# A change to a kernel

A Trainium2 kernel in Tile. Each change is traced through the code before it is run; then its result is given, and at the end why.

## The inputs

From the reference program:

~~~python
D_MODEL = 1024
BATCH = 1
SEQ = 512
DEPTH = 1
GRID_W = 64
CTX_LEN = 256
RWKV_HEADS = 8
RWKV_HEAD_DIM = 64
RWKV_WIDTH = RWKV_HEADS * RWKV_HEAD_DIM
DECAY_LORA = 64
ICLR_LORA = 64
GATE_LORA = 128
SGU_WIDTH = 512
SGU_GROUPS = 8
CHUNK = 128
N_EXPERTS = 32
TOP_K = 4
D_EXPERT = D_MODEL
SWIGLU_LIMIT = 7.0
SWIGLU_ALPHA = 1.702
ROW_BLOCK = 128
N_BRANCHES = 2
RMS_EPS = 1e-6
LN_EPS = 1e-5
GN_EPS = 64e-5
RWKV_SPLIT = (RWKV_WIDTH, RWKV_WIDTH, RWKV_WIDTH, DECAY_LORA, DECAY_LORA, ICLR_LORA, ICLR_LORA, GATE_LORA)
RWKV_COLS = 3 * RWKV_WIDTH + 2 * DECAY_LORA + 2 * ICLR_LORA + GATE_LORA
SGU_COLS = 2 * SGU_WIDTH
GATE_COLS = N_BRANCHES * D_MODEL
IN_COLS = RWKV_COLS + SGU_COLS + GATE_COLS
kernel_name = 'hybrid_rwkv7_chunksgu_moe_dit_layer'
_first_inputs = setup_inputs
_narrow_inputs = setup_inputs
~~~

The reference program's inputs, by name, type and shape:

~~~text
x: float32 [1, 512, 1024]
c: float32 [1, 1024]
ctx: float32 [1, 256, 1024]
c_ctx: float32 [1024]
w_ada: float32 [1, 1024, 6144]
b_ada: float32 [1, 6144]
norm1_g: float32 [1, 1024]
w_in: float32 [1, 1024, 4992]
shift_mu: float32 [1, 1920]
decay_w0: float32 [1, 2, 512]
decay_lora_b: float32 [1, 2, 64, 512]
iclr_a0: float32 [1, 2, 512]
iclr_lora_b: float32 [1, 2, 64, 512]
gate_lora_b: float32 [1, 128, 512]
k_k: float32 [1, 512]
k_a: float32 [1, 512]
r_k: float32 [1, 8, 64]
gn_w: float32 [1, 512]
gn_b: float32 [1, 512]
w_out_rwkv: float32 [1, 512, 1024]
sgu_ln_w: float32 [1, 512]
sgu_ln_b: float32 [1, 512]
sgu_w_spatial: float32 [1, 8, 128, 128]
sgu_b_spatial: float32 [1, 8, 128]
w_out_sgu: float32 [1, 512, 1024]
w_o: float32 [1, 1024, 1024]
norm2_g: float32 [1, 1024]
router_w: float32 [1, 1024, 32]
router_b: float32 [1, 32]
exp_w_gate: float32 [1, 32, 1024, 1024]
exp_b_gate: float32 [1, 32, 1024]
exp_w_up: float32 [1, 32, 1024, 1024]
exp_b_up: float32 [1, 32, 1024]
exp_w_down: float32 [1, 32, 1024, 1024]
exp_b_down: float32 [1, 32, 1024]
final_norm_g: float32 [1024]
~~~

## The kernel

This version passes the check below. Parts that the changes do not touch are left out, as marked.

~~~python
import math
from contextlib import ExitStack
import concourse.bass as bass
import concourse.tile as tile
from concourse import mybir
F32 = mybir.dt.float32
F32R = mybir.dt.float32r
BF = mybir.dt.bfloat16
I32 = mybir.dt.int32
U32 = mybir.dt.uint32
AF = mybir.ActivationFunctionType
OP = mybir.AluOpType
PSUM = bass.MemoryType.PSUM
DRAM = bass.MemoryType.DRAM
D = 1024
NCTX = 256
NLAT = 512
NT = NCTX + NLAT
NE = 32
ES = math.exp(-0.5)
FILLA = [2, 1, 1] * 16
UNIT = 6
NS0 = 8
TPOOL = 2
RAW = 6
# ... lines 26 to 32 stand in the diff
PRE, PRE1 = (5, 9, 12), (12, 13, 14)
S_END, S_AB, S_SUB, NSUB, S_BON = 14, 14, 17, 4, 16
C_TRI = 0
C_MSK = C_TRI + 260
C_MSKC = C_MSK + 256
C_BLK = C_MSKC + 64
C_HS = C_BLK + 128
C_M01 = C_HS + 160
C_TRIS = C_M01 + 2
NEARLY = C_TRIS + 128
C_IOTA = 0
# ... lines 44 to 50 stand in the diff
V_KK = V_MU + 15
V_KA = V_KK + 4
V_RK = V_KA + 4
V_GNW = V_RK + 4
V_GNB = V_GNW + 4
V_A0 = V_GNB + 4
NVEC = V_A0 + 8
def make_consts():
    import numpy as np
    c = np.zeros((128, NEARLY + NLATE), np.float32)
# ... lines 61 to 63 left out
    same = (p[:, None] // 64 == p[None, :] // 64)
# ... lines 65 to 90 left out
    l = c[:, NEARLY:]
    l[:, C_IOTA:C_IOTA + 128] = np.arange(128)
    l[:, C_IOTA1:C_IOTA1 + 128] = 1 + np.arange(128)
    c[:, C_TRIS:C_TRIS + 128] = p[:, None] < p[None, :]
    for i in range(4):
        l[:, C_TOK + 3 * i] = 128 * i
# ... lines 97 to 102 stand in the diff
            for j in range(0, 64, 32):
                hst[j + 2 * pr + h, 128 * pr + 64 * h:128 * pr + 64 * h + 64] = 1.0
    return c, hst, first
def layout(inp):
    import numpy as np
    g = {k: np.asarray(v) for k, v in inp.items()}
# ... lines 109 to 134 left out
    return bass.AP(tensor=ap1d.tensor, offset=ap1d.offset, ap=[[0, n]] + [list(x) for x in ap1d.ap])
class K:
    def __init__(self, tc, A, out):
        self.tc, self.nc, self.A, self.out = tc, tc.nc, A, out
# ... lines 139 to 141 left out
        mm(ps, aH, bH, start=first, stop=False)
        mm(ps, aL, bH, start=False, stop=False)
        return mm(ps, aH, bL, start=False, stop=last)
    def load(self, ap, shape, tag="raw", eng=None):
# ... lines 146 to 150 left out
    def split(self, raw, shape, pool_share=0.0):
        nc = self.nc
        n = shape[0] * shape[1]
        h = self.ring.tile([128, self.rn], F32R, name="wh")
        lo = self.ring.tile([128, self.rn], F32R, name="wl")
# ... lines 156 to 165 left out
    def consts(self):
        nc, A = self.nc, self.A
        cp = self.cpool
        self.late = cp.tile([128, NLATE], F32, name="late")
# ... lines 170 to 173 left out
        self.ident, self.sel2, self.selB, self.cls = first[:, 0:128], first[:, 128:130], first[0:44, 130:142], first[:, 142:148]
        self.eps = cp.tile([128, 6], F32, name="eps")
        for i, e in enumerate((1e-6, 1e-5, 64e-5, 1e-12, 7.0, 1.702 * 7.0)):
            nc.vector.memset(self.eps[:, i:i + 1], e)
    def ada_mm(self, n, ps):
        nc = self.nc
        nc.tensor.matmul(ps, self.sel4[:, n:n + 1].to_broadcast([44, 128]), self.bada, start=True, stop=False)
        for c in range(2):
            for h in range(2):
                raw = self.rB.tile([128, 1024], F32, name="raw").rearrange("p (a b) -> p a b", a=4)
                cs = slice(256 * c, 256 * c + 256)
# ... lines 185 to 213 left out
    def row_stats(self, x, pool, rs, n=1024):
        nc = self.nc
        junk = self.cH[:, 0:4, :].rearrange("p a b -> p (a b)")
        ss = pool.tile([128, 1], F32, name="ss")
        nc.scalar.activation(junk, x, AF.Square, accum_out=ss)
        sd = pool.tile([128, 1], F32, name="sd")
        nc.scalar.activation(sd, ss, AF.Sqrt, bias=self.eps[:, 0:1], scale=1.0 / n)
        nc.vector.reciprocal(rs, sd)
    def norm_in(self, tmp, x):
        nc = self.nc
        rs = tmp.tile([128, 1], F32, name="rs")
        self.row_stats(x, tmp, rs)
        nc.vector.tensor_scalar(x, x, rs, None, op0=OP.mult)
# ... lines 227 to 236 left out
        nc.scalar.activation(F, ps, AF.Copy, scale=mu(0))
# ... lines 238 to 247 left out
        nc.scalar.activation(F, ps, AF.Copy, scale=mu(0))
# ... lines 249 to 252 left out
        pl = self.ps.tile([128, 512], F32, name="acc")
        pc = self.ps.tile([128, 256], F32, name="b1") if ctx else None
# ... lines 255 to 265 left out
    def ada_row(self, j, tmp):
        nc = self.nc
        row = tmp.tile([1, 1024], F32, name="mrow", bufs=1)
        for h in range(2):
# ... lines 270 to 272 left out
            mH = tmp.tile([128, 512], F32R, name="mH", bufs=1)
# ... lines 274 to 277 left out
            pt = self.psK.tile([1, 512], F32, name="pt")
# ... lines 279 to 285 left out
    def start(self, pool, tmp, hcp):
        nc, A = self.nc, self.A
# ... lines 288 to 313 left out
        wa = [aload(2, 0, self.ring.tile([128, 2048], F32, name="wh").rearrange("p (a b) -> p a b", a=4))]
# ... lines 315 to 323 left out
        xT = tmp.tile([128, 8, NLAT], F32, name="xT", bufs=1)
# ... lines 325 to 351 left out
        ps = ada_tile("acc")
# ... lines 353 to 358 left out
        ps = ada_tile("acc")
# ... lines 360 to 368 left out
        H = self.ring.tile([128, 2048], F32R, name="wh").rearrange("p (a b) -> p a b", a=8)
        L = self.ring.tile([128, 2048], F32R, name="wl").rearrange("p (a b) -> p a b", a=8)
# ... lines 371 to 403 left out
        ps = ada_tile("acc")
# ... lines 405 to 412 left out
        ps = ada_tile("acc")
# ... lines 414 to 464 left out
    def proj_rwkv(self, pool, tmp):
        nc, A = self.nc, self.A
# ... lines 467 to 470 left out
        for dst, c0, m0, ctx in ((self.d_k, 512, 3, True), (self.d_v, 1024, 7, True), (self.d_r, 0, 11, False)):
            for c in range(2):
                raw = self.kraw if c0 == 512 and c == 0 else self.wload(w, 0, 8, c0 + 256 * c, 256)
# ... lines 474 to 530 left out
        nc, A = self.nc, self.A
# ... lines 532 to 546 left out
        self.P = {}
# ... lines 548 to 560 left out
        return bass.AP(tensor=x.tensor, offset=x.offset + t0, ap=[s[0], [t1 - t0, 2], [1, 256]])
    def pre_load(self, p):
        nc = self.nc
        W = self.W1
        G = self.P[p] = {}
        for n, src, bufs in (("k", self.d_k, 1), ("kk", self.d_kk, 1)):
# ... lines 567 to 570 left out
        cs = slice(128 * p, 128 * p + 128)
        A = self.A
# ... lines 573 to 582 left out
    def pre(self, p, sb):
        nc = self.nc
        W = self.W1
# ... lines 586 to 598 left out
        nc.scalar.activation(sg, sg, AF.Tanh, scale=0.5)
# ... lines 600 to 616 left out
        for d in range(2):
# ... lines 618 to 622 left out
            E = W.tile([128, 4, 65], F32, name="EIE")
# ... lines 624 to 685 left out
    def solve_sub(self, p, j0, j1):
# ... lines 687 to 689 left out
        if j0 == 0:
            M = G["M"] = W.tile([128, 32, 32], F32, name="Mu")
            T = G["T"] = W.tile([128, 32, 32], F32, name="Tu")
# ... lines 693 to 695 left out
        M, T = G["M"], G["T"]
# ... lines 697 to 702 left out
    def solve_join(self, p, half):
        nc = self.nc
        W = self.W1
        G = self.P[p]
        TT = self.TT[p % 2]
        if half == 0:
            T = G["T"]
# ... lines 710 to 734 left out
    def chain_prep(self, p, i):
        nc = self.nc
        W = self.W2
# ... lines 738 to 746 left out
        pt = self.psC.tile([128, 4, 128], F32, name="prep")
# ... lines 748 to 776 left out
    def chain(self, p, i):
        nc = self.nc
        W = self.W2
# ... lines 780 to 797 left out
        up = self.psC.tile([128, 2, 64], F32, name="ch", bufs=2)
# ... lines 799 to 836 left out
    def readout(self, p):
        nc = self.nc
        W = self.W2
# ... lines 840 to 844 left out
        ps = self.psR.tile([128, 512], F32, name="pre", bufs=2)
        nc.tensor.matmul(ps, blk, y, start=True, stop=True)
# ... lines 847 to 849 left out
        ps = self.psR.tile([128, 512], F32, name="pre", bufs=2)
        nc.tensor.matmul(ps, blk, sq, start=True, stop=True)
        nc.scalar.activation(sq, ps, AF.Sqrt, bias=self.eps[:, 2:3], scale=1.0 / 64)
# ... lines 853 to 891 left out
    def sgu(self, pool, tmp, step):
        nc, A = self.nc, self.A
        sb = A["sgu_b_spatial"]
        z = tmp.tile([128, 4, 512], F32, name="z")
        for c in range(4):
# ... lines 897 to 900 left out
            pt = self.ps.tile([128, 4, 128], F32, name="b1")
# ... lines 902 to 916 left out
        for i in range(4):
# ... lines 918 to 923 left out
            rs = tmp.tile([128, 1], F32, name="lrs", bufs=2)
# ... lines 925 to 937 left out
            ps = self.ps.tile([128, 4, 128], F32, name="acc")
# ... lines 939 to 957 left out
                ps = self.ps.tile([128, 512], F32, name="acc")
# ... lines 959 to 968 left out
        ps = self.psC.tile([128, 512], F32, name="fill")
# ... lines 970 to 980 left out
        nc.scalar.activation(g, ps, AF.Tanh, scale=0.5)
# ... lines 982 to 996 left out
    def merge_load(self, pool):
# ... lines 998 to 1004 left out
        for c in range(4):
            cs = slice(256 * c, 256 * c + 256)
# ... lines 1007 to 1020 left out
    def merge(self, keep):
        nc = self.nc
        self.mH = keep.tile([128, 8, 512], F32R, name="mH")
        acc = {}
        def part(o, k0, k1):
            if o not in acc:
                acc[o] = self.ps.tile([128, 512], F32, name="acc", bufs=6)
# ... lines 1028 to 1045 left out
    def wo_load(self, c):
        w = self.A["w_o"].rearrange("(k p) c -> p k c", p=128)
        cs = slice(256 * c, 256 * c + 256)
        H = self.mbW.tile([128, 8, 256], F32R, name="wh", bufs=4)
        L = self.mbW.tile([128, 8, 256], F32R, name="wh", bufs=4)
# ... lines 1051 to 1058 left out
    def project_out(self, c, H, L, tiles=range(4)):
        nc = self.nc
        cs = slice(256 * c, 256 * c + 256)
        for i in tiles:
            ps = self.ps.tile([128, 256], F32, name="acc", bufs=6)
# ... lines 1064 to 1071 left out
    def route_load(self, tmp, pool):
        nc, A = self.nc, self.A
# ... lines 1074 to 1081 left out
        self.oh = pool.tile([128, 4, 4, 32], F32, name="oh")
        self.mx = pool.tile([128, 4, 8], F32, name="mx")
        self.sel = tmp.tile([128, 4, 32], BF, name="sel")
        self.sums = tmp.tile([128, 3, 32], BF, name="sums")
# ... lines 1086 to 1088 left out
        self.tiles = {}
# ... lines 1090 to 1092 left out
        ps = self.ps.tile([128, 32], F32, name="acc", bufs=6)
# ... lines 1094 to 1096 left out
    def route_x(self, i, c0, c1):
        nc = self.nc
        tmp, g2 = self.rt[:2]
        if i not in self.tiles:
            self.tiles[i] = {"xg": tmp.tile([128, 1024], F32, name="xg", bufs=2), "ss": tmp.tile([128, 3], F32, name="ss", bufs=2), "n": 0}
        T = self.tiles[i]
        cs = slice(256 * c0, 256 * c1)
        x = self.xn[:, i, cs]
        nc.vector.tensor_mul(T["xg"][:, cs], x, g2[:, cs])
# ... lines 1106 to 1108 left out
    def route_T(self, i, c0, c1):
        nc = self.nc
        tmp, _, _, rw, _, _ = self.rt
        T = self.tiles[i]
# ... lines 1113 to 1115 left out
        pt = self.psN.tile([128, 4, 128], F32, name="b1")
# ... lines 1117 to 1119 left out
            nc.tensor.transpose(pt[:, j, :], T["xg"][:, 128 * k:128 * k + 128], self.ident)
# ... lines 1121 to 1124 left out
    def route_tile(self, i):
        nc = self.nc
        tmp, g2, sh2, rw, rb, _ = self.rt
        oh, sel = self.oh, self.sel
        iota = self.late[:, C_IOTA:C_IOTA + 128]
        T = self.tiles[i]
        ss, xg = T["ss"], T["xg"]
# ... lines 1132 to 1134 left out
        rs = tmp.tile([128, 1], F32, name="rs", bufs=2)
# ... lines 1136 to 1161 left out
    def route(self, tmp, pool):
        nc = self.nc
        oh, sel = self.oh, self.sel
        pp = self.ps.tile([128, 4, 32], F32, name="acc", bufs=6)
        with self.after(self.last_lg):
            nc.tensor.matmul(pp.rearrange("p a e -> p (a e)"), self.tri, sel.rearrange("p a e -> p (a e)"), start=True, stop=False)
            nc.tensor.matmul(pp[:, 1:].rearrange("p a e -> p (a e)"), self.ones, self.sums.rearrange("p a e -> p (a e)"), start=False, stop=True)
        self.pm1 = pool.tile([128, 4, 32], F32, name="pm1")
        nc.vector.scalar_tensor_tensor(self.pm1, pp, 1.0, sel, op0=OP.add, op1=OP.mult)
        self.pm = pool.tile([128, 4, 32], F32, name="pm")
        self.pos = pool.tile([128, 4, 32], F32, name="pos")
        nc.scalar.copy(self.pos, pp)
        self.tokb = pool.tile([128, 4, 3], BF, name="tokb")
        nc.vector.tensor_copy(self.tokb.rearrange("p a b -> p (a b)"), self.late[:, C_TOK:C_TOK + 12])
    def counts(self, pool):
        nc = self.nc
        nc.vector.tensor_scalar_add(self.pm, self.pm1, -1.0)
        pc = self.ps.tile([128, 32], F32, name="b1")
        ch = self.moe.tile([128, 4, 32], BF, name="ch")
        nc.vector.tensor_scalar(ch, self.pm, 0.0, None, op0=OP.is_ge)
        for j in range(4):
            nc.tensor.matmul(pc, self.ones, ch[:, j, :], start=(j == 0), stop=(j == 3))
        mc = self.moe.tile([128, 1], F32, name="mc")
# ... lines 1185 to 1274 stand in the diff
            nc.vector.tensor_copy(w[:, :, j, :], w[:, :, 0, :])
        yield
# ... lines 1277 to 1292 stand in the diff
            return self.fetched.pop((e, n))
        t = self.mraw.tile([128, 2048], F32, name="raw", bufs=RAW)
        v = t.rearrange("p (a b) -> p a b", a=2)
        if n < 8:
            k = 2 * (n % 4)
            src = A["exp_w_up" if n >= 4 else "exp_w_gate"][e].rearrange("(p k) f -> p k f", k=8)[:, k:k + 2, :]
# ... lines 1299 to 1303 left out
    def expert_prefetch(self):
        self.fetched = {}
        f = {(0, n): self.expert_raw(0, n) for n in range(RAW)}
        self.fetched = f
    def after(self, ins):
        from contextlib import nullcontext
# ... lines 1310 to 1312 left out
        h = self.mbW.tile([128, 2048], F32R, name="wh", bufs=4)
# ... lines 1314 to 1318 left out
        lo = self.mraw.tile([128, 2048], F32R, name="wl", bufs=WLB)
        self.nc.vector.tensor_sub(lo, t, h)
        return h, lo
    def block(self, ps, xs, k0, w, first, last):
        mm = self.nc.tensor.matmul
        xH, xL = xs
        wh, wl = w
        for kk in range(2):
            for c in range(2):
                cs = slice(1024 * kk + 512 * c, 1024 * kk + 512 * c + 512)
                mm(ps[:, c, :], xH[:, k0 + kk, :], wh[:, cs], start=first and kk == 0, stop=False)
                mm(ps[:, c, :], xL[:, k0 + kk, :], wh[:, cs], start=False, stop=False)
        for kk in range(2):
            for c in range(2):
                cs = slice(1024 * kk + 512 * c, 1024 * kk + 512 * c + 512)
                mm(ps[:, c, :], xH[:, k0 + kk, :], wl[:, cs], start=False, stop=last and kk == 1)
    def x_tiles(self):
        return [self.moex.tile([128, 8, 128], F32R, name=n, bufs=XB) for n in ("xH", "xL")]
    def gather_x(self, p, xT):
        nc = self.nc
        oh = self.moex.tile([128, 4, 2, 128], F32R, name="xg", bufs=2)
        io = self.late[:, C_IOTA1:C_IOTA1 + 128].rearrange("p (a b s) -> p a b s", a=1, b=1).to_broadcast([128, 4, 2, 128])
        pm = self.pm1[:, :, 2 * p:2 * p + 2].rearrange("p i (e s) -> p i e s", s=1).to_broadcast([128, 4, 2, 128])
        nc.vector.tensor_tensor(oh, io, pm, op=OP.is_equal)
        x = [self.x_tiles() for _ in range(2)]
        for j in range(2):
            xT[2 * p + j] = x[j]
        yield
        for q in range(4):
            for hl, src in enumerate((self.mH, self.mL)):
                ps = self.ps.tile([128, 2, 2, 128], F32, name="b1")
                for c in range(2):
                    for i in range(4):
                        nc.tensor.matmul(ps[:, c].rearrange("p e s -> p (e s)"), src[:, 2 * q + c, 128 * i:128 * i + 128],
                                         oh[:, i].rearrange("p e s -> p (e s)"), start=(i == 0), stop=(i == 3))
                for e in range(2):
                    nc.scalar.copy(x[e][hl][:, 2 * q:2 * q + 2, :], ps[:, :, e, :])
# ... lines 1356 to 1362 stand in the diff
            return
        if q == 0:
            xT[e] = self.x_tiles()
        pt = self.ps.tile([128, 4, 128], F32, name="b1")
        for j in range(4):
            k = 4 * q + j
            nc.tensor.transpose(pt[:, j, :], self.xg[e][:, 128 * k:128 * k + 128], self.ident)
        ks = slice(4 * q, 4 * q + 4)
        xH, xL = xT[e]
        nc.scalar.copy(xH[:, ks, :], pt)
        nc.vector.tensor_sub(xL[:, ks, :], pt, xH[:, ks, :])
    def bias_mm(self, ps, e, w):
        for c in range(2):
            self.nc.tensor.matmul(ps[:, c, :], self.selE[:, w, e:e + 1].to_broadcast([128, 128]), self.bias[:, 512 * c:512 * c + 512], start=True, stop=False)
    def gate_sig(self, E):
        nc = self.nc
        g = E["gp"].rearrange("p a b -> p (a b)")
        sg = E["sg"] = self.moe.tile([128, 1024], F32, name="sg")
        nc.scalar.activation(sg, g, AF.Relu, scale=-1.0, bias=self.eps[:, 4:5])
        nc.scalar.activation(sg, sg, AF.Sigmoid, scale=-1.702, bias=self.eps[:, 5:6])
    def gate_mul(self, E):
        g = E["gp"].rearrange("p a b -> p (a b)")
        gg = E["gg"] = self.moe.tile([128, 1024], F32, name="gg")
        self.nc.vector.scalar_tensor_tensor(gg, g, 7.0, E["sg"], op0=OP.min, op1=OP.mult)
    def up_clamp(self, E):
        u = E["u"] = self.moe.tile([128, 1024], F32, name="sg")
        self.nc.vector.tensor_scalar(u, E["up"].rearrange("p a b -> p (a b)"), 7.0, -7.0, op0=OP.min, op1=OP.max)
        E["a"] = self.moe.tile([128, 8, 128], F32, name="am")
    def up_half(self, E, h):
        v4 = lambda x: x[:, 512 * h:512 * h + 512].rearrange("t (p k) -> t k p", k=4)
        self.nc.vector.scalar_tensor_tensor(E["a"][:, 4 * h:4 * h + 4, :], v4(E["u"]), 1.0, v4(E["gg"]), op0=OP.add, op1=OP.mult)
    def turn(self, E, h):
        nc = self.nc
        pt = self.ps.tile([128, 4, 128], F32, name="b1")
        for k in range(4):
            nc.tensor.transpose(pt[:, k, :], E["a"][:, 4 * h + k, :], self.ident)
        aH = self.moe.tile([128, 4, 128], F32R, name="aH", bufs=2)
        aL = self.moe.tile([128, 4, 128], F32R, name="aL", bufs=2)
        nc.scalar.copy(aH, pt)
# ... lines 1402 to 1411 stand in the diff
        for c in range(2):
            cs = slice(512 * c, 512 * c + 512)
            bl = tmp.tile([128, 512], F32, name="biasf", bufs=1)
            for q in range(4):
                n = ("exp_b_gate", "exp_b_up")[q // 2]
                nc.sync.dma_start(bl[32 * q:32 * q + 32, :], A[n][:, cs])
            hi = tmp.tile([128, 512], F32R, name="biash", bufs=1)
            nc.scalar.copy(hi, bl)
            for q in range(2):
                nc.scalar.copy(self.bias[64 * q:64 * q + 32, cs], hi[64 * q:64 * q + 32])
                nc.gpsimd.tensor_sub(self.bias[64 * q + 32:64 * q + 64, cs], bl[64 * q + 32:64 * q + 64], hi[64 * q + 32:64 * q + 64])
        z = tmp.tile([128, 2, 32], F32, name="selz", bufs=1)
        nc.gpsimd.memset(z, 0.0)
        for j in range(4):
# ... lines 1426 to 1447 stand in the diff
        seq = []
        for r in range(NE + 1):
            if r < NE:
                seq += [(r, r, n, n) for n in range(4)]
            if r:
                seq += [(r, r - 1, 8 + n, 4 + n) for n in range(4)]
            if r < NE:
# ... lines 1455 to 1459 left out
        def low(i):
            if i < len(seq):
                lo[i] = self.wlow(*hi.pop(i))
        xT, Es = {}, {}
        g = self.gather_x(0, xT)
# ... lines 1465 to 1487 stand in the diff
                self.bias_mm(E["gp"], r, 0)
            elif pos == 1 and P:
                self.up_clamp(P)
                self.up_half(P, 0)
            elif pos == 2 and P:
                self.up_half(P, 1)
            elif pos == 4:
                P["dn"] = ps.tile([128, 2, 512], F32, name="dn", bufs=1)
                if r == NE:
                    self.x_load(1)
                    self.up_clamp(P)
# ... lines 1499 to 1504 stand in the diff
                self.gate_mul(E)
            elif pos == 8:
                E["up"] = ps.tile([128, 2, 512], F32, name="up", bufs=1)
# ... lines 1508 to 1513 stand in the diff
            elif pos < 8:
                k = pos - 4
                self.block(P["dn"], P["aT", k // 2], 2 * (k % 2), w, k == 0, k == 3)
            else:
                self.block(E["up"], X, 2 * (pos - 8), w, False, pos == 11)
            if P and pos == 2:
                self.turn(P, 0)
            elif pos == 4:
# ... lines 1522 to 1538 stand in the diff
        yield
        pt = self.ps.tile([128, 4, 128], F32, name="b1")
        for i in range(4):
            nc.tensor.transpose(pt[:, i, :], oh[:, i, :], self.ident)
        self.wT = self.keep[:, 0:512].rearrange("p (a b) -> p a b", a=4)
        nc.scalar.copy(self.wT, pt)
    def x_load(self, j):
        nc = self.nc
        for i, n in ((2 * j, "xH"), (2 * j + 1, "xL")):
            x = self.moex.tile([128, 1024], F32, name=n, bufs=XB)
            nc.sync.dma_start(x, self.d_xn[128 * i:128 * i + 128, :])
            self.xf.append(x)
        t = self.keep[:, 1024 + 1024 * j:2048 + 1024 * j]
        if j == 0:
            self.fin = t
            nc.sync.dma_start(t, bcast_rows(self.A["final_norm_g"]))
# ... lines 1555 to 1590 stand in the diff
        rs = pool.tile([128, 1], F32, name="rs", bufs=2)
        ss = pool.tile([128, 2], F32, name="ss", bufs=2)
        part = [slice(1024 // n * c, 1024 // n * (c + 1)) for c in range(n)]
        for c in range(n):
            nc.scalar.activation(o[:, part[c]], x[:, part[c]], AF.Square, accum_out=ss[:, c:c + 1])
        if n == 2:
            nc.vector.tensor_add(ss[:, 0:1], ss[:, 0:1], ss[:, 1:2])
        nc.scalar.activation(rs, ss[:, 0:1], AF.Sqrt, bias=self.eps[:, 0:1], scale=1.0 / 1024)
        nc.vector.reciprocal(rs, rs)
        for c in range(n):
            if i < TPOOL and pool is self.moe:
                nc.scalar.activation(o[:, part[c]], x[:, part[c]], AF.Copy, scale=rs[:, 0:1])
                nc.gpsimd.tensor_mul(o[:, part[c]], o[:, part[c]], self.fin[:, part[c]])
            else:
                nc.vector.scalar_tensor_tensor(o[:, part[c]], x[:, part[c]], rs, self.fin[:, part[c]], op0=OP.mult, op1=OP.mult)
            nc.sync.dma_start(self.out[128 * i:128 * i + 128, part[c]], o[:, part[c]])
    def overflow(self, tmp):
        nc, tc, A = self.nc, self.tc, self.A
        ds = bass.ds
        rv = nc.values_load(self.maxc[0:1, 0:1], min_val=0, max_val=512)
        with tc.If(rv > 128):
            scr = [self.mraw.tile([128, 2, 1024], F32, name="raw", bufs=RAW) for _ in range(2)]
            xg, y = scr[0][:, 0, :], scr[0][:, 1, :]
            xT, aT = (scr[1][:, j, :].rearrange("p (k t) -> p k t", k=8) for j in range(2))
# ... lines 1615 to 1617 left out
            with tc.For_i(0, NE, 1) as e:
                pme = tmp.tile([128, 4], F32, name="o_pme")
                nc.sync.dma_start(pme, self.d_pm[ds(e, 1)].rearrange("a p i -> p (a i)"))
                for b in range(1, 4):
                    oh = tmp.tile([128, 4, 128], BF, name="o_oh")
# ... lines 1623 to 1626 left out
                    ps = self.ps.tile([128, 2], F32, name="b1")
# ... lines 1628 to 1634 left out
                    for q in range(2):
                        pt = self.ps.tile([128, 4, 128], F32, name="b1")
# ... lines 1637 to 1639 left out
                    for h in range(2):
                        gu = []
                        for w, n in ((0, "gate"), (1, "up")):
                            pg = self.ps.tile([128, 512], F32, name=("gp", "up")[w], bufs=1)
                            for q in range(2):
                                wt = self.mbW.tile([128, 4, 512], F32, name="wh", bufs=4)
# ... lines 1646 to 1662 left out
                        pt = self.ps.tile([128, 4, 128], F32, name="b1")
# ... lines 1664 to 1667 left out
                        pd = self.ps.tile([128, 512], F32, name="dn", bufs=1)
                        for h in range(2):
                            wt = self.mbW.tile([128, 4, 512], F32, name="wh", bufs=4)
# ... lines 1671 to 1676 left out
            ga2 = self.row_tile(tmp, "o_ga2", self.d_mod[3])
            self.fin = self.row_tile(tmp, "o_fin", self.A["final_norm_g"])
            for i in range(4):
                x = self.xf[i]
                acc = xg
                nc.vector.memset(acc, 0.0)
                for k in range(4):
                    nc.gpsimd.indirect_dma_start(out=y, out_offset=None, in_=d2, in_offset=bass.IndirectOffsetOnAxis(ap=self.dst2[:, i, k:k + 1], axis=0))
                    nc.vector.scalar_tensor_tensor(acc, y, self.wts2[:, i, k:k + 1], acc, op0=OP.mult, op1=OP.add)
                nc.vector.tensor_mul(acc, acc, ga2)
                nc.vector.tensor_add(x, x, acc)
                self.final_norm(i, tmp, tmp.tile([128, 1024], F32, name="wh", bufs=1))
    def dyn_row(self, b, e, c0, n):
        return b[bass.ds(e, 1), c0:c0 + n].to_broadcast([128, n])
    def build(self):
        tc, nc = self.tc, self.nc
        with ExitStack() as st:
            ent = st.enter_context
            self.pool_every = PEV0
            self.cpool = ent(tc.tile_pool(name="consts", bufs=1))
            dram = ent(tc.tile_pool(name="dram", bufs=1, space=DRAM))
            self.d_yb = dram.tile([8, 128, 512], F32, name="d_yb")
            self.d_ga = dram.tile([8, 128, 512], F32, name="d_ga")
            self.d_gyb = dram.tile([8, 128, 512], F32, name="d_gyb")
# ... lines 1701 to 1709 stand in the diff
            self.d_v = dram.tile([4, 128, NT], F32, name="d_v")
            self.d_r = dram.tile([4, 128, NLAT], F32, name="d_r")
            self.d_ya = dram.tile([4, 128, NLAT], F32, name="d_ya")
            self.consts()
            self.small = ent(tc.tile_pool(name="small", bufs=1))
            early = ExitStack()
            er = early.enter_context
            self.early = er(tc.tile_pool(name="early", bufs=1, side="right"))
            self.cst = self.early.tile([128, NEARLY], F32, name="cst")
            ringB = ExitStack()
            rB = self.rB = ringB.enter_context(tc.tile_pool(name="ringB", bufs=2))
# ... lines 1721 to 1723 left out
            with tc.tile_pool(name="ring", bufs=2) as self.ring:
                with tc.tile_pool(name="hC", bufs=1) as hcp:
                    self.ps = psA.enter_context(tc.tile_pool(name="psA", bufs=2, space=PSUM))
                    with tc.tile_pool(name="tmpA", bufs=2) as tmp, tc.tile_pool(name="psS", bufs=1, space=PSUM) as self.psS:
# ... lines 1728 to 1733 left out
                    with tc.tile_pool(name="tmpB", bufs=1) as tmp, tc.tile_pool(name="psK", bufs=1, space=PSUM) as self.psK:
# ... lines 1735 to 1743 left out
            with tc.tile_pool(name="wk1b", bufs=1, side="right") as self.W1:
# ... lines 1745 to 1753 left out
                with tc.tile_pool(name="pr", bufs=1) as pool:
                    with tc.tile_pool(name="tmpC", bufs=1) as tmp:
                        self.sgu(pool, tmp, step)
                    with tc.tile_pool(name="tmpD", bufs=1) as tmp:
# ... lines 1758 to 1770 left out
            with tc.tile_pool(name="psC", bufs=1, space=PSUM) as self.psC:
# ... lines 1772 to 1777 left out
            self.psN = rt(tc.tile_pool(name="psN", bufs=2, space=PSUM, side="right"))
            mbL = self.mbL = ent(tc.tile_pool(name="moel", bufs=1, side="right"))
            self.mL = mbL.tile([128, 8, 512], F32R, name="mL")
            self.mbW = ent(tc.tile_pool(name="moew", bufs=1, side="right"))
            mb = self.mb = ent(tc.tile_pool(name="moeb", bufs=1, side="right"))
# ... lines 1783 to 1795 left out
            self.mraw = ent(tc.tile_pool(name="mraw", bufs=1))
            with tc.tile_pool(name="tmpG", bufs=1) as tmp:
# ... lines 1798 to 1825 left out
            self.ps = ent(tc.tile_pool(name="psB", bufs=2, space=PSUM))
            self.moex = ent(tc.tile_pool(name="moex", bufs=1))
            with tc.tile_pool(name="moe", bufs=1) as self.moe:
                self.experts()
            with tc.tile_pool(name="ovf", bufs=1) as tmp:
# ... lines 1831 to 1837 left out
    A = {}
# ... lines 1839 to 1845 left out
~~~

## The check

Each version is built for the chip and then run in the instruction-level simulator with its race detector on. The run must end, and the outputs must be finite and agree with the reference within bounds. A version can fail by a data race, a semaphore race, a deadlock, NaN or inf, wrong values, a read of memory that it has not written, or a refusal by the build. The simulator fills memory that was never written with NaN and refuses most reads of bytes that still belong to an earlier tile. Tile gives a tile its slot at its first write; tiles of one tag take their slots in the order in which the code first writes them, while other ready work may be reordered; a deadlock over slots is found when the kernel is built.

## Change 1, to the kernel above

~~~diff
--- before.py
+++ after.py
@@ -26,7 +26,8 @@
 NHOLD = 4
 NHOLD2 = 4
 XB = 3
-NMM = 4
+NMM = 2
+NTAB = 4096
 WLB = 3
 PEV0, PEV1 = 99, 4
 NW = [1, 2, 2, 0, 2, 0, 1, 2, 3, 2, 2, 2, 2]
@@ -44,7 +45,8 @@
 C_TOK = C_IOTA + 128
 C_EB = C_TOK + 12
 C_IOTA1 = C_EB + 32
-NLATE = C_IOTA1 + 128
+C_SPARE = C_IOTA1 + 128
+NLATE = C_SPARE + 1
 V_C = 0
 V_N1 = V_C + 16
 V_MU = V_N1 + 8
@@ -97,6 +99,7 @@
         l[:, C_TOK + 3 * i + 1] = p
         l[:, C_TOK + 3 * i + 2] = 1.0
     l[:, C_EB:C_EB + 32] = 1024.0 * np.arange(32)
+    l[:, C_SPARE] = NLAT + 1 + p
     hst = np.zeros((40, 512), np.float32)
     for pr in range(4):
         for h in range(2):
@@ -1185,90 +1188,78 @@
         nc.vector.tensor_reduce(mc, pc, axis=mybir.AxisListType.X, op=OP.max)
         self.maxc = pool.tile([128, 1], I32, name="maxc")
         nc.vector.tensor_copy(self.maxc, mc)
-    def scratch(self, *shape):
-        t = self.mraw.tile([128, 2048], F32, name="raw", bufs=RAW)
-        n = math.prod(shape)
-        names = "abcd"[:len(shape)]
-        return t[:, :n].rearrange(f"p ({' '.join(names)}) -> p {' '.join(names)}", **dict(zip(names, shape)))
-    def weights(self, pool):
+    def places(self, pool):
         nc = self.nc
         moe = self.moe
         oh, mx = self.oh, self.mx
         ex = moe.tile([128, 4, 4], F32, name="ex")
         nc.vector.tensor_sub(ex, mx[:, :, 0:4], mx[:, :, 0:1].to_broadcast([128, 4, 4]))
         nc.scalar.activation(ex, ex, AF.Exp)
-        yield
+        eb = self.late[:, C_EB:C_EB + 32]
+        pe = moe.tile([128, 4, 32], F32, name="pe")
+        nc.vector.tensor_add(pe, self.pos, eb.rearrange("p (a e) -> p a e", a=1).to_broadcast([128, 4, 32]))
+        dst = moe.tile([128, 4, 4], F32, name="dst")
+        sc = self.moex.tile([128, 2, 4, 4, 32], F32, name="xg", bufs=2)
+        t = sc[:, 0]
+        nc.vector.tensor_mul(t, oh, pe.rearrange("p a (b e) -> p a b e", b=1).to_broadcast([128, 4, 4, 32]))
+        nc.vector.tensor_reduce(dst, t, axis=mybir.AxisListType.X, op=OP.add)
+        e_ = self.e_ = moe.tile([128, 4, 4], F32, name="dse")
+        t = sc[:, 1]
+        nc.vector.tensor_mul(t, oh, eb.rearrange("p (a b e) -> p a b e", a=1, b=1).to_broadcast([128, 4, 4, 32]))
+        nc.vector.tensor_reduce(e_, t, axis=mybir.AxisListType.X, op=OP.add)
         sm = moe.tile([128, 4, 1], F32, name="sm")
         nc.vector.tensor_reduce(sm.rearrange("p a b -> p (a b)"), ex, axis=mybir.AxisListType.X, op=OP.add)
         nc.vector.reciprocal(sm, sm)
         self.wts = pool.tile([128, 4, 4], F32, name="wts")
         nc.vector.tensor_mul(self.wts, ex, sm.to_broadcast([128, 4, 4]))
-        yield
-        eb = self.late[:, C_EB:C_EB + 32]
-        pe = moe.tile([128, 4, 32], F32, name="pe")
-        nc.vector.tensor_add(pe, self.pos, eb.rearrange("p (a e) -> p a e", a=1).to_broadcast([128, 4, 32]))
-        dst = moe.tile([128, 4, 4], F32, name="dst")
-        t = self.scratch(4, 4, 32)
-        nc.vector.tensor_mul(t, oh, pe.rearrange("p a (b e) -> p a b e", b=1).to_broadcast([128, 4, 4, 32]))
-        nc.vector.tensor_reduce(dst, t, axis=mybir.AxisListType.X, op=OP.add)
-        yield
-        e_ = moe.tile([128, 4, 4], F32, name="dse")
-        t = self.scratch(4, 4, 32)
-        nc.vector.tensor_mul(t, oh, eb.rearrange("p (a b e) -> p a b e", a=1, b=1).to_broadcast([128, 4, 4, 32]))
-        nc.vector.tensor_reduce(e_, t, axis=mybir.AxisListType.X, op=OP.add)
-        yield
-        f = moe.tile([128, 4, 4], F32, name="dsf")
+        f = self.f_ = moe.tile([128, 4, 4], F32, name="dsf")
         nc.vector.tensor_sub(f, dst, e_)
-        big = moe.tile([128, 4, 4], F32, name="big")
+        big = self.big = moe.tile([128, 4, 4], F32, name="big")
         nc.vector.tensor_scalar(big, f, 128.0, None, op0=OP.is_ge)
         s = moe.tile([128, 4, 4], F32, name="dst")
-        nc.vector.scalar_tensor_tensor(s, e_, 0.125, f, op0=OP.mult, op1=OP.add)
-        self.slot = pool.tile([128, 4, 4], I32, name="slot")
-        nc.vector.scalar_tensor_tensor(self.slot, big, 8192.0, s, op0=OP.mult, op1=OP.add)
-        self.slot_table(pool)
-        self.f_, self.e_, self.big = f, e_, big
-    def weights_end(self, pool):
+        nc.vector.tensor_scalar(s, f, 32.0, None, op0=OP.mult)
+        nc.vector.scalar_tensor_tensor(s, e_, 1.0 / 1024, s, op0=OP.mult, op1=OP.add)
+        slot = pool.tile([128, 4, 4], I32, name="slot")
+        nc.vector.scalar_tensor_tensor(slot, big, 8192.0, s, op0=OP.mult, op1=OP.add)
+        tw = pool.tile([128, 4, 4, 2], F32, name="tw")
+        nc.vector.tensor_copy(tw[:, :, :, 1], self.wts)
+        lt = self.late[:, C_TOK:C_TOK + 12].rearrange("p (i c) -> p i c", c=3)
+        nc.vector.tensor_add(sm, lt[:, :, 0:1], lt[:, :, 1:2])
+        nc.vector.tensor_scalar_add(tw[:, :, :, 0], sm.to_broadcast([128, 4, 4]), 1.0)
+        for i in range(4):
+            for k in range(4):
+                nc.gpsimd.indirect_dma_start(out=self.d_tab[4 * i + k], out_offset=bass.IndirectOffsetOnAxis(ap=slot[:, i, k:k + 1], axis=0),
+                                             in_=tw[:, i, k, :], in_offset=None, bounds_check=128 * NE - 1, oob_is_err=False)
+        self.tab = moe.tile([128, 16, NE, 2], F32, name="am")
+        for j, t in enumerate(self.d_tab):
+            (nc.sync, nc.scalar)[j % 2].dma_start(self.tab[:, j], t.rearrange("(s e) a -> s e a", e=NE))
+    def slot_rows(self, pool):
+        nc = self.nc
+        moe = self.moe
+        v = moe.tile([128, NE, 2], F32, name="slv")
+        nc.vector.tensor_reduce(v, self.tab.rearrange("p j e a -> p e a j"), axis=mybir.AxisListType.X, op=OP.add)
+        self.wslot = pool.tile([128, NE], F32, name="wslot")
+        nc.vector.tensor_copy(self.wslot, v[:, :, 1])
+        em = moe.tile([128, NE], F32, name="slm")
+        nc.vector.tensor_scalar(em, v[:, :, 0], 0.0, None, op0=OP.is_equal)
+        self.slots = pool.tile([128, NE], I32, name="slots")
+        nc.vector.scalar_tensor_tensor(self.slots, em, 1025.0, v[:, :, 0], op0=OP.mult, op1=OP.add)
+        nc.vector.tensor_scalar_add(self.slots, self.slots, -1.0)
+        yield
+        nc.vector.tensor_scalar(em, em, self.late[:, C_SPARE:C_SPARE + 1], None, op0=OP.mult)
+        self.slotd = pool.tile([128, NE], I32, name="slotd")
+        nc.vector.scalar_tensor_tensor(self.slotd, v[:, :, 0], -1.0, em, op0=OP.add, op1=OP.add)
+    def sum_start(self, pool):
         nc = self.nc
         moe = self.moe
         oh = self.oh
-        f, e_, big = self.f_, self.e_, self.big
         self.keepR = self.mbL.tile([128, 4096], F32R, name="mL")
         self.keep = self.mb.tile([128, 4096], F32, name="mH")
-        wl = moe.tile([128, 4, 4], F32, name="ex")
-        nc.vector.tensor_mul(wl, self.wts, oh[:, :, :, NE - 1])
-        self.wlast = pool.tile([128, 4, 1], F32, name="wlast")
-        nc.vector.tensor_reduce(self.wlast.rearrange("p a b -> p (a b)"), wl, axis=mybir.AxisListType.X, op=OP.add)
-        yield
-        yield from self.down_bias(pool, oh)
-        yield
-        self.wts2 = pool.tile([128, 4, 4], F32, name="wts2")
-        nc.vector.tensor_mul(self.wts2, self.wts, big)
-        nc.vector.tensor_sub(self.wts, self.wts, self.wts2)
-        yield
-        g = moe.tile([128, 4, 4], F32, name="dst")
-        nc.vector.tensor_scalar_min(g, f, 127.0)
-        self.dsti = pool.tile([128, 4, 4], I32, name="dsti")
-        nc.vector.scalar_tensor_tensor(g, e_, 0.125, g, op0=OP.mult, op1=OP.add)
-        nc.vector.tensor_scalar_min(self.dsti, g, 128.0 * (NE - 1))
-        nc.vector.tensor_scalar(g, f, 128.0, -128.0, op0=OP.max, op1=OP.add)
-        self.dst2 = pool.tile([128, 4, 4], I32, name="dst2")
-        nc.vector.scalar_tensor_tensor(self.dst2, e_, 0.375, g, op0=OP.mult, op1=OP.add)
-    def slot_table(self, pool):
-        nc = self.nc
-        tok = pool.tile([128, 4], I32, name="tok")
-        lt = self.late[:, C_TOK:C_TOK + 12].rearrange("p (i c) -> p i c", c=3)
-        nc.vector.tensor_add(tok.rearrange("p (i c) -> p i c", c=1), lt[:, :, 0:1], lt[:, :, 1:2])
-        for i in range(4):
-            for k in range(4):
-                nc.gpsimd.indirect_dma_start(out=self.d_tab, out_offset=bass.IndirectOffsetOnAxis(ap=self.slot[:, i, k:k + 1], axis=0),
-                                             in_=tok[:, i:i + 1], in_offset=None, bounds_check=128 * NE - 1, oob_is_err=False)
-        self.slots = pool.tile([128, NE], I32, name="slots")
-        nc.gpsimd.dma_start(self.slots, self.d_tab.rearrange("(e s) a -> s (e a)", s=128))
-    def down_bias(self, pool, oh):
-        nc = self.nc
-        moe = self.moe
-        w = self.scratch(4, 3, 32)
-        u = self.scratch(4, 4, 32)
+        w = self.keep[:, 0:384].rearrange("p (i j e) -> p i j e", i=4, j=3)
+        u = self.keep[:, 512:1024].rearrange("p (i k e) -> p i k e", i=4, k=4)
+        b = self.keep[0:96, 1024:2048]
+        for j in range(3):
+            nc.sync.dma_start(b[32 * j:32 * j + 32, :], self.A["exp_b_down"])
         nc.vector.tensor_mul(u, oh, self.wts.rearrange("p a (k b) -> p a k b", b=1).to_broadcast([128, 4, 4, 32]))
         nc.vector.tensor_reduce(w[:, :, 0, :], u.rearrange("p a k e -> p a e k"), axis=mybir.AxisListType.X, op=OP.add)
         for j in range(1, 3):
@@ -1277,16 +1268,38 @@
         pt = self.ps.tile([96, 4, 128], F32, name="b1")
         for i in range(4):
             nc.tensor.transpose(pt[:, i, :], w[:, i].rearrange("p a e -> p (a e)"), self.ident)
-        self.wD = self.keepR[0:96, 0:512].rearrange("p (a b) -> p a b", a=4)
-        nc.scalar.copy(self.wD, pt)
-        nc.vector.tensor_sub(self.wD[32:64], pt[32:64], self.wD[32:64])
-        b = self.mraw.tile([96, 2048], F32, name="raw", bufs=RAW)[:, :1024]
-        for j in range(3):
-            nc.sync.dma_start(b[32 * j:32 * j + 32, :], self.A["exp_b_down"])
+        wD = self.keepR[0:96, 0:512].rearrange("p (a b) -> p a b", a=4)
+        nc.scalar.copy(wD, pt)
+        nc.vector.tensor_sub(wD[32:64], pt[32:64], wD[32:64])
         yield
-        self.bD = self.keepR[0:96, 512:1536]
-        nc.scalar.copy(self.bD, b)
-        nc.vector.tensor_sub(self.bD[64:96], b[64:96], self.bD[64:96])
+        bD = self.keepR[0:96, 512:1536]
+        nc.scalar.copy(bD, b)
+        nc.vector.tensor_sub(bD[64:96], b[64:96], bD[64:96])
+        yield
+        for i in range(4):
+            for c in range(2):
+                ps = self.ps.tile([128, 512], F32, name="b1")
+                nc.tensor.matmul(ps, wD[:, i, :], bD[:, 512 * c:512 * c + 512], start=True, stop=True)
+                o = self.keep[:, 2048 + 512 * c:2560 + 512 * c]
+                nc.scalar.copy(o, ps)
+            nc.sync.dma_start(self.d_acc[128 * i:128 * i + 128, :], self.keep[:, 2048:3072])
+            yield
+        nc.sync.dma_start(self.d_acc[NLAT:NLAT + 128, :], self.keep[:, 2048:3072])
+        yield
+    def beyond(self, pool):
+        nc = self.nc
+        moe = self.moe
+        f, e_, big = self.f_, self.e_, self.big
+        self.wts2 = pool.tile([128, 4, 4], F32, name="wts2")
+        nc.vector.tensor_mul(self.wts2, self.wts, big)
+        g = moe.tile([128, 4, 4], F32, name="dst")
+        nc.vector.tensor_scalar(g, f, 128.0, -128.0, op0=OP.max, op1=OP.add)
+        self.dst2 = pool.tile([128, 4, 4], I32, name="dst2")
+        nc.vector.scalar_tensor_tensor(self.dst2, e_, 0.375, g, op0=OP.mult, op1=OP.add)
+        wl = moe.tile([128, 4, 4], F32, name="ex")
+        nc.vector.tensor_mul(wl, self.wts, self.oh[:, :, :, NE - 1])
+        self.wlast = pool.tile([128, 4, 1], F32, name="wlast")
+        nc.vector.tensor_reduce(self.wlast.rearrange("p a b -> p (a b)"), wl, axis=mybir.AxisListType.X, op=OP.add)
     def expert_raw(self, e, n):
         A = self.A
         if (e, n) in self.fetched:
@@ -1356,7 +1369,8 @@
                 yield
     def x_rows(self, e):
         t = self.xg[e] = self.moex.tile([128, 1024], F32, name="xg", bufs=2)
-        self.nc.gpsimd.indirect_dma_start(out=t, out_offset=None, in_=self.d_h2, in_offset=bass.IndirectOffsetOnAxis(ap=self.slots[:, e:e + 1], axis=0))
+        self.nc.gpsimd.indirect_dma_start(out=t, out_offset=None, in_=self.d_h2, in_offset=bass.IndirectOffsetOnAxis(ap=self.slots[:, e:e + 1], axis=0),
+                                          bounds_check=NLAT - 1, oob_is_err=False)
     def x_turn(self, e, q, xT):
         nc = self.nc
         if e not in self.xg:
@@ -1402,10 +1416,11 @@
         nc.vector.tensor_sub(aL, pt, aH)
         E["aT", h] = aH, aL
     def y_out(self, E):
-        y = E["y"] = self.moe.tile([128, 1024], F32, name="am")
-        self.nc.scalar.copy(y, E["dn"].rearrange("p a b -> p (a b)"))
-        if E["e"] < NE - 1:
-            self.nc.scalar.dma_start(self.d_y[128 * E["e"]:128 * E["e"] + 128, :], y)
+        nc = self.nc
+        e = E["e"]
+        y = self.moe.tile([128, 1024], F32, name="am")
+        nc.scalar.activation(y, E["dn"].rearrange("p a b -> p (a b)"), AF.Copy, scale=self.wslot[:, e:e + 1])
+        nc.gpsimd.indirect_dma_start(out=self.d_acc, out_offset=bass.IndirectOffsetOnAxis(ap=self.slotd[:, e:e + 1], axis=0), in_=y, in_offset=None, compute_op=OP.add)
     def expert_bias(self, tmp, m):
         nc, A = self.nc, self.A
         self.bias = m.tile([128, 1024], F32R, name="bias", bufs=1)
@@ -1426,22 +1441,24 @@
             nc.gpsimd.tensor_copy(z[32 * j:32 * j + 32, j // 2, :], self.ident[32 * j:32 * j + 32, 32 * j:32 * j + 32])
         self.selE = m.tile([128, 2, 32], F32R, name="selE", bufs=1)
         nc.gpsimd.tensor_copy(self.selE, z)
-        zi = tmp.tile([128, 32], I32, name="zi", bufs=1)
-        nc.gpsimd.memset(zi, 0)
-        nc.sync.dma_start(self.d_tab.rearrange("(p e) a -> p (e a)", p=128), zi)
+        zi = tmp.tile([128, 64], F32, name="zi", bufs=1)
+        nc.gpsimd.memset(zi, 0.0)
+        for t in self.d_tab:
+            nc.gpsimd.dma_start(t.rearrange("(p e) a -> p (e a)", p=128), zi)
     def experts(self):
         self.xf, self.xg = [], {}
         self.nsplit = 0
         ET = mybir.EngineType
         with self.tc.manual_schedule(engines={ET.PE, ET.Activation, ET.DVE}):
-            y = self.expert_chain()
-        self.finish(y)
+            self.expert_chain()
     def side(self):
+        yield from self.sum_start(self.small)
+        yield from self.slot_rows(self.small)
+        yield
         self.counts(self.small)
         yield
-        yield from self.weights(self.small)
-    def side_end(self):
-        yield from self.weights_end(self.small)
+        self.beyond(self.small)
+        yield
         yield from self.last_table()
     def expert_chain(self):
         ps = self.ps
@@ -1465,23 +1482,22 @@
         next(g)
         for i in range(3):
             high(i)
-            if i:
-                low(i - 1)
+        self.places(self.small)
+        low(0)
+        low(1)
         for _ in g:
             pass
-        gather, side, side_end = iter(()), self.side(), self.side_end()
+        side = self.side()
         for i, (r, e, n, pos) in enumerate(seq):
             high(i + 3)
             low(i + 2)
             if r < NE and pos == 0:
                 Es[r] = {"e": r}
             E, P = Es.get(r), Es.get(r - 1)
-            if pos == 0 and r % 2 == 1 and r + 1 < NMM:
-                gather = self.gather_x((r + 1) // 2, xT)
             if pos == 0:
                 X = xT.pop(r)
                 E["gp"] = ps.tile([128, 2, 512], F32, name="gp", bufs=1)
-                if NMM <= r + 2 < NE:
+                if 4 <= r + 2 < NE:
                     self.x_rows(r + 2)
                 if r == NE - 1:
                     self.x_load(0)
@@ -1499,6 +1515,9 @@
                     self.up_half(P, 0)
                     self.turn(P, 0)
                     self.up_half(P, 1)
+            elif r == NE and pos > 5:
+                self.x_sum(2 * pos - 12)
+                self.x_sum(2 * pos - 11)
             elif pos == (5 if P else 9) and E:
                 self.gate_sig(E)
             elif pos == (6 if P else 10) and E:
@@ -1508,6 +1527,8 @@
                 self.bias_mm(E["up"], r, 1)
             elif pos == 9:
                 self.y_out(P)
+                if r == NE - 1:
+                    self.sum_load()
             w = lo.pop(i)
             if pos < 4:
                 self.block(E["gp"], X, 2 * pos, w, False, pos == 3)
@@ -1522,17 +1543,13 @@
                 self.turn(P, 1)
             elif pos in (6, 8) and r < NE and P:
                 self.x_turn(r + 1, pos // 2 - 3, xT)
-            if r == 1:
-                next(gather, None)
-            next(side if r < 2 else side_end, None)
-        self.y_out(P)
-        return P["y"]
+            next(side, None)
+            if r == 1 and pos in (3, 5):
+                self.x_rows(2 + (pos == 5))
+        self.finish(P)
     def last_table(self):
         nc = self.nc
-        z = self.mraw.tile([128, 2048], F32, name="raw", bufs=RAW)[0:1, :1024]
-        nc.vector.memset(z, 0.0)
-        nc.scalar.dma_start(self.d_y[128 * (NE - 1):128 * (NE - 1) + 1, :], z)
-        oh = self.scratch(4, 128)
+        oh = self.keep[:, 512:1024].rearrange("p (a b) -> p a b", a=4)
         io = self.late[:, C_IOTA:C_IOTA + 128].rearrange("p (a s) -> p a s", a=1).to_broadcast([128, 4, 128])
         nc.vector.tensor_tensor(oh, io, self.pm[:, :, NE - 1:NE].to_broadcast([128, 4, 128]), op=OP.is_equal)
         nc.vector.tensor_mul(oh, oh, self.wlast.to_broadcast([128, 4, 128]))
@@ -1555,36 +1572,47 @@
         else:
             self.ga2 = t
             nc.sync.dma_start(t, bcast_rows(self.d_mod[3]))
-    def finish(self, y):
-        nc = self.nc
-        yg = {}
-        for i in range(4):
-            for k in range(4):
-                if k % 2 == 0:
-                    t = self.mraw.tile([128, 2, 1024], F32, name="raw", bufs=RAW)
-                yg[i, k] = t[:, k % 2, :]
-                nc.gpsimd.indirect_dma_start(out=yg[i, k], out_offset=None, in_=self.d_y, in_offset=bass.IndirectOffsetOnAxis(ap=self.dsti[:, i, k:k + 1], axis=0))
+    def sum_load(self):
+        self.sums = []
+        for j in range(2):
+            t = self.mraw.tile([128, 2, 1024], F32, name="raw", bufs=RAW)
+            self.nc.sync.dma_start(t, self.d_acc[256 * j:256 * j + 256, :].rearrange("(i p) d -> p i d", p=128))
+            self.sums += [t[:, 0, :], t[:, 1, :]]
+    def x_sum(self, i):
+        self.nc.vector.tensor_mul(self.sums[i], self.sums[i], self.ga2)
+        self.nc.vector.tensor_add(self.xf[i], self.xf[i], self.sums[i])
+    def finish(self, P):
+        nc = self.nc
+        dn = P["dn"]
+        y = self.moe.tile([128, 1024], F32, name="am")
+        for c in range(2):
+            cs = slice(512 * c, 512 * c + 512)
+            nc.vector.tensor_mul(y[:, cs], dn[:, c, :], self.ga2[:, cs])
+        pss = []
         for i in range(4):
             x = self.xf[i]
-            ps = self.ps.tile([128, 2, 512], F32, name=("gp", "up")[i % 2], bufs=1)
-            dg = self.keep[:, 512 + 256 * (i % 2):768 + 256 * (i % 2)].rearrange("p (a b) -> p a b", a=2)
-            for k in range(2):
-                nc.scalar.activation(dg[:, k, :], self.ident, AF.Copy, scale=self.wts[:, i, k:k + 1])
+            ps = self.ps.tile([128, 2, 512], F32, name=("gp", "up", "dn", "gp")[i], bufs=1)
             for c in range(2):
                 cs = slice(512 * c, 512 * c + 512)
-                for k in range(2):
-                    nc.tensor.matmul(ps[:, c, :], dg[:, k, :], yg[i, k][:, cs], start=(k == 0), stop=False)
-                nc.tensor.matmul(ps[:, c, :], self.wD[:, i, :], self.bD[:, cs], start=False, stop=False)
+                nc.tensor.matmul(ps[:, c, :], self.ident, x[:, cs], start=True, stop=False)
                 nc.tensor.matmul(ps[:, c, :], self.wT[:, i, :], y[:, cs], start=False, stop=True)
-            acc = self.mbW.tile([128, 2048], F32, name="wh", bufs=4)[:, :1024]
-            nc.vector.scalar_tensor_tensor(acc, yg[i, 2], self.wts[:, i, 2:3], ps.rearrange("p a b -> p (a b)"), op0=OP.mult, op1=OP.add)
-            nc.vector.scalar_tensor_tensor(acc, yg[i, 3], self.wts[:, i, 3:4], acc, op0=OP.mult, op1=OP.add)
+            o = self.mbW.tile([128, 2048], F32, name="wh", bufs=4)[:, :1024]
+            pf = ps.rearrange("p a b -> p (a b)")
+            rs = self.moe.tile([128, 1], F32, name="rs", bufs=2)
+            ss = self.moe.tile([128, 1], F32, name="ss", bufs=2)
+            nc.scalar.activation(o, pf, AF.Square, accum_out=ss)
+            nc.scalar.activation(rs, ss, AF.Sqrt, bias=self.eps[:, 0:1], scale=1.0 / 1024)
+            nc.vector.reciprocal(rs, rs)
             n = 1 + (i == 3)
             for c in range(n):
                 cs = slice(1024 // n * c, 1024 // n * (c + 1))
-                nc.vector.tensor_mul(acc[:, cs], acc[:, cs], self.ga2[:, cs])
-                nc.vector.tensor_add(x[:, cs], x[:, cs], acc[:, cs])
-            self.final_norm(i, self.moe, acc, n)
+                nc.vector.scalar_tensor_tensor(o[:, cs], pf[:, cs], rs, self.fin[:, cs], op0=OP.mult, op1=OP.mult)
+                nc.sync.dma_start(self.out[128 * i:128 * i + 128, cs], o[:, cs])
+            pss.append(pf)
+            if i == 0:
+                nc.scalar.copy(x, pf)
+        for i in range(1, 4):
+            nc.scalar.copy(self.xf[i], pss[i])
     def final_norm(self, i, pool, o, n=1):
         nc = self.nc
         x = self.xf[i]
@@ -1701,9 +1729,9 @@
             self.d_mod = dram.tile([4, 1024], F32, name="d_mod")
             self.d_h2 = dram.tile([NLAT, 1024], F32, name="d_h2")
             self.d_xn = dram.tile([NLAT, 1024], F32, name="d_xn")
-            self.d_y = dram.tile([(NE - 1) * 128 + 1, 1024], F32, name="d_y")
+            self.d_acc = dram.tile([NLAT + 128, 1024], F32, name="d_acc")
             self.d_y2 = dram.tile([NE, 3, 128, 1024], F32, name="d_y2")
-            self.d_tab = dram.tile([NE * 128, 1], I32, name="d_tab")
+            self.d_tab = [dram.tile([128 * NE, 2], F32, name=f"d_tab{j}") for j in range(16)]
             self.d_pm = dram.tile([NE, 128, 4], F32, name="d_pm")
             self.d_k = dram.tile([4, 128, NT], F32, name="d_k")
             self.d_kk = dram.tile([4, 128, NT], F32, name="d_kk")
~~~

### Trace

1. Inventory, in diff order.
 - Constants: NMM 4→2, NTAB (no printed use), one extra `late` column C_SPARE = 513+p.
 - `weights`/`scratch` become `places`: tag "xg" scratch `sc`, sixteen scatters into `d_tab[j]` [4096,2], `tab` under tag "am".
 - `slot_rows`: slots, wslot, slotd.
 - `sum_start`: keep/keepR, bias product into `d_acc` [640,1024].
 - `beyond`: wts2, dst2, wlast.
 - `x_rows` gains a bounds check.
 - `y_out` scales and scatter-adds.
 - `expert_bias` zeroes sixteen tables.
 - `expert_chain`/`side` reschedule; `last_table` moves `oh` into keep.
 - `sum_load`, `x_sum`, a new `finish`; DRAM tiles change.

2. Constants. NLATE = C_SPARE+1, so the column is the last one; `c` has width NEARLY+NLATE, and `l[:, C_SPARE] = NLAT + 1 + p` writes it. The load lines of `late` are left out; the tile is [128, NLATE].

3. Table arithmetic. `f = dst - e_` is the position in the expert, and `e_` is 1024·e. s = 32f + e. For f=127, e=31 this is 4095, equal to the bound 128·NE−1. From f=128, big adds 8192 and the write is skipped. tw = (token+1, weight), with sm = 128i+p taken after wts has read sm. The read `"(s e) a -> s e a"` with e=32 puts slot s on the partition. tab[:, j] is [128,32,2] and matches. Each (expert, position) belongs to one pair, so the sum over j has one nonzero term. Indices within one scatter do not repeat.

4. Who fills the tables? `nc.gpsimd.memset(zi, 0.0)` and sixteen DMAs of [128,64] = 8192 floats = 4096·2. All rows are written before the scatters, and Tile records those writes to the DRAM tiles. No NaN remains in `tab`.

5. Does "am" deadlock? Tab takes it first; the next taker is `E["a"]`, written by `up_half(P, 0)` at r=1, pos 1. DVE follows code order here, so the reduction of tab must come earlier. r=0 has eight iterations (pos 0–3 and, in partly hidden lines, 8–11), so r=1 pos 1 is iteration 9. Nine `next(side)` calls precede it. `sum_start` yields after the copies, after wD, after bD, four times in the loop, and once at the end: eight. The ninth call, at the end of iteration 8, runs `tensor_reduce(v, self.tab...)`. It is emitted just before `up_half`. No cycle, though the margin is zero iterations.

6. Are slots ready for x_rows(2)? Call 9 writes slots and wslot, call 10 writes slotd. `self.x_rows(2 + (pos == 5))` first runs at iteration 11. The first `y_out` is at r=1 pos 9. Both are later.

7. Slots of "xg": oh of gather_x takes the first, sc the second, and x_rows(2) and x_rows(3) follow in these two. x_rows(4) at r=2 pos 0 needs x_turn(2, ·), emitted at r=1 pos 6 and 8. x_turn(3) at r=2 frees the other for x_rows(5) at r=3. The order closes.

8. Empty slots. With v0=0, em=1, slots = 1025−1 = 1024, over the bound 511, so the row is skipped by `oob_is_err=False`. An expert averages 64 tokens, so empty rows are certain, and `x_turn` transposes all 128 partitions of `self.xg[e]`. Is anything there NaN? oh covers 4·2·128 = 1024 floats of 0/1; sc covers 2·4·4·32 = 1024 finite floats, both halves written. Later fills leave earlier tokens. So the values are finite, each slot is a column of its own, and wslot is 0 there. Does the simulator count skipped rows as still belonging to oh or sc? That depends on whether it marks by access pattern or by byte moved. The Trainium skill does not say. This stays open as the main risk.

9. Scatter-add targets. An occupied slot gives v0−1 = token; an empty one gives −1+513+p = 512+p, at most 639, inside 640 rows. All distinct within one DMA. The Trainium skill's DMA page warns that repeated indices lose additions, and that an accumulate beside another access of the same bytes loses writes. The first is excluded by the distinct indices; for the second, every access goes to the tile `d_acc`, so Tile orders the chain. Rows 512–639 are initialised by `self.d_acc[NLAT:NLAT + 128, :]`. The add issues from gpsimd, as that page requires for accumulate.

10. keep/keepR. mH and mL are last read in gather_x(0), drained by `for _ in g: pass` before side starts; no second gather exists. In keep: w 0:384, u 512:1024, b 1024:2048 on 96 partitions, o 2048:3072. oh of last_table reuses 512:1024 after u's reduction; wT takes 0:512 after the transposes; fin and ga2 arrive at r=31 and 32, after the DMAs of o. Tracked overlaps inside one tile. The "b1" products are 512 floats, one bank.

11. x_tiles: pair 0 takes two of XB=3; x_turn(2) takes the third; x_turn(3) at r=2 waits for expert 0's, finished in r=0. Closed.

12. The tail. `sum_load` follows y_out for e=30 at r=31 pos 9, reading d_acc after that add. It takes two of six "raw" slots; the last down weights turn over the rest. x_sum covers i=0,1 at pos 6 and i=2,3 at pos 7, after x_load(1) at pos 4. For r=32, E is None, so the new branch hides nothing needed.

13. finish. y = dn·ga2 for expert 31; `wT` carries wlast, and multiplying columns commutes with the token matmul. Rows past 127 are excluded by the one-hot. PSUM: i=2 reuses "dn" after the DVE multiply has read it; i=3 reuses "gp" after `nc.scalar.copy(x, pf)` for i=0, emitted before it, and after i=0's norm. No cycle. Each 512-column half starts its own bank with `start=True`. The remaining xf copies serve overflow, which adds wts2 parts only; full biases are already in d_acc.

14. Other operands. Exp and Copy scales are [128,1]; int32 slots up to 8192+ are exact in fp32. The eight table loads on ACT wait for scatters that need only DVE results emitted earlier. SBUF growth is a few hundred bytes, so no sum is formed.

15. Weighing. Arithmetic, slot order and dependencies close. The one unresolved place is step 8, the skipped gather rows, which would be a refused read. Its riskiest access, the transpose of `self.xg[e]`, is kept finite by sc's placement under "xg" and harmless by wslot and the spare rows. The forecast leans to a pass, with that refusal as the alternative.

Verdict before the run: it passes the check (chance of passing: 61 in 100).

### Result

The version passed the check. It also gave the right result on a Trainium2 chip.

## Why change 1 passed

A near version deadlocked:

~~~text
DeadlockException: Deadlock detected!
Tile mH_8347 (needed by I-8348, InstDMACopy from kernel.py::1266) is waiting for a slot of tag 'mH' (without tag= or offset=, a tile's tag is its name) of pool 'moeb' (bufs=1); all of that tag's slots are held by mH_7170.
Tile raw_8145 (needed by I-8146, InstTensorTensor from kernel.py::1208) is waiting for a slot of tag 'raw' (without tag= or offset=, a tile's tag is its name) of pool 'mraw' (bufs=6); all of that tag's slots are held by raw_8090, raw_8092, raw_8094, raw_8096, raw_8098, raw_8100.
[cut]
~~~

From that version to this one (the hunks that bear on the fault; 2 others are left out):

~~~diff
--- before.py
+++ after.py
@@ -1189,9 +1189,4 @@
         self.maxc = pool.tile([128, 1], I32, name="maxc")
         nc.vector.tensor_copy(self.maxc, mc)
-    def scratch(self, *shape):
-        t = self.mraw.tile([128, 2048], F32, name="raw", bufs=RAW)
-        n = math.prod(shape)
-        names = "abcd"[:len(shape)]
-        return t[:, :n].rearrange(f"p ({' '.join(names)}) -> p {' '.join(names)}", **dict(zip(names, shape)))
     def places(self, pool):
         nc = self.nc
@@ -1205,9 +1200,10 @@
         nc.vector.tensor_add(pe, self.pos, eb.rearrange("p (a e) -> p a e", a=1).to_broadcast([128, 4, 32]))
         dst = moe.tile([128, 4, 4], F32, name="dst")
-        t = self.scratch(4, 4, 32)
+        sc = self.moex.tile([128, 2, 4, 4, 32], F32, name="xg", bufs=2)
+        t = sc[:, 0]
         nc.vector.tensor_mul(t, oh, pe.rearrange("p a (b e) -> p a b e", b=1).to_broadcast([128, 4, 4, 32]))
         nc.vector.tensor_reduce(dst, t, axis=mybir.AxisListType.X, op=OP.add)
         e_ = self.e_ = moe.tile([128, 4, 4], F32, name="dse")
-        t = self.scratch(4, 4, 32)
+        t = sc[:, 1]
         nc.vector.tensor_mul(t, oh, eb.rearrange("p (a b e) -> p a b e", a=1, b=1).to_broadcast([128, 4, 4, 32]))
         nc.vector.tensor_reduce(e_, t, axis=mybir.AxisListType.X, op=OP.add)
@@ -1235,5 +1231,5 @@
                 nc.gpsimd.indirect_dma_start(out=self.d_tab[4 * i + k], out_offset=bass.IndirectOffsetOnAxis(ap=slot[:, i, k:k + 1], axis=0),
                                              in_=tw[:, i, k, :], in_offset=None, bounds_check=128 * NE - 1, oob_is_err=False)
-        self.tab = self.scratch(16, NE, 2)
+        self.tab = moe.tile([128, 16, NE, 2], F32, name="am")
         for j, t in enumerate(self.d_tab):
             (nc.sync, nc.scalar)[j % 2].dma_start(self.tab[:, j], t.rearrange("(s e) a -> s e a", e=NE))
~~~

The easiest place to break is scratch space in `places`. It is emitted after `high(0..2)` but before `low(0)`, and DVE is in `manual_schedule`, so it keeps code order. `expert_prefetch` fills all RAW = 6 "raw" slots, and each printed release on DVE is the `tensor_sub(lo, t, h)` of a `low`, which comes after `places`.

The near version took its products from `self.scratch(...)`, tag "raw". Its message shows this: `raw_8145`, needed by an InstTensorTensor, waits while six raw tiles hold every slot. DVE waits at that multiply, and the `low` that would free a slot stands behind it. The `mH_8347` wait is likely a consequence: the gather that last reads the old mH stands behind the ACT-issued `tab` loads, which also needed raw.

This version writes `sc` under "xg" (bufs=2). Only `oh` of `gather_x(0)` holds a slot, so the second is free. `tab` takes "am", free until `up_half(P, 0)` at r=1, pos 1. `tensor_reduce(v, self.tab...)` is emitted on the ninth `next(side)`, one iteration earlier.

The rule, tiles of a tag taking slots in code order at first write, is the check's; the held tiles come from the message.

The trace in hindsight. Step 14 is false in a detail: it gives Exp a [128,1] scale, but `nc.scalar.activation(ex, ex, AF.Exp)` passes no scale; only the Copy in `y_out` takes one, and nothing rests on the slip. Steps 5 and 7 decided it: eight yields before the ninth `next(side)`, at iteration 8, with `up_half` at iteration 9; and "xg" going oh, sc, x_rows(2), x_rows(3). At `places` the trace never examined "raw" (step 12 counts it only at the tail), the tag whose six prefetched tiles made the near version deadlock, and ranked step 8 above the slots. For step 8's open question the pass shows only that, in the simulator, rows skipped by `oob_is_err=False` are not refused when `x_turn` reads them here. Step 5's r=0 trip count and step 2's load of `late` rest on left-out lines.

To carry over. When scratch is taken from a tag that a prefetch has filled, check whether the instruction that frees a slot comes later on the same in-order engine than the scratch's first write; for scratch moved to another tag, count the iterations to that tag's next taker.
